# A change to a kernel

A Trainium2 kernel in raw Bass. Each change is traced through the code before it is run; then its result is given, and at the end why.

## The inputs

From the reference program:

~~~python
D_MODEL = 1024
BATCH = 1
SEQ = 512
DEPTH = 1
GRID_W = 64
CTX_LEN = 256
NORM_EPS = 1e-6
N_MOD = 6
NA_HEADS = 16
NA_HEAD_DIM = 64
NA_WIDTH = NA_HEADS * NA_HEAD_DIM
NA_KH = 8
NA_KW = 16
ROPE_BASE = 10000.0
SSD_WIDTH = 2 * D_MODEL
SSD_HEAD_DIM = 64
SSD_HEADS = SSD_WIDTH // SSD_HEAD_DIM
SSD_GROUPS = 4
SSD_STATE = 128
SSD_CONV = 5
SSD_CHUNK = 128
SSD_XBC = SSD_WIDTH + 2 * SSD_GROUPS * SSD_STATE
N_EXPERTS = 16
EXPERT_FF = 2048
EC_CAPACITY_FACTOR = 2
IN_COLS = 3 * NA_WIDTH + SSD_WIDTH + SSD_XBC + 2 * SSD_HEADS + 2 * D_MODEL
RW_HEADS = 8
RW_HEAD_DIM = 64
RW_DIM = RW_HEADS * RW_HEAD_DIM
W_LORA = 64
A_LORA = 64
G_LORA = 128
GN_EPS = 64e-5
MLA_HEADS = 8
QK_NOPE = 64
QK_ROPE = 32
V_HEAD = 64
Q_LORA = 384
KV_LORA = 256
ROPE_THETA = 10000.0
Q_BLOCK = 128
N_GROUPS = 4
EXPERTS_PER_GROUP = 8
N_EXPERTS_2 = N_GROUPS * EXPERTS_PER_GROUP
TOP_K = 2
D_EXPERT = 256
EXPERT_BLOCK = 256
RW_COLS = 3 * RW_DIM + W_LORA + A_LORA + G_LORA
GATE_COLS = 2 * D_MODEL
def setup_inputs(seed=0):
    out = dict(first_inputs(seed))
    for name, value in second_inputs(seed + 1).items():
        if name != "x":
            out[name + "_2"] = value
    return out
def setup_inputs(seed=0):
    import zlib
    import numpy as np
    out = dict(_drawn_inputs(seed))
    spreads = {}
    factors = {'norm_post_ffn': 3.226,
     'na_rpb': 6.68,
     'rw_w_up_2': 30.433,
     'rw_k_k_2': 20.048,
     'rw_k_a_2': 12.867,
     'rw_gn_w_2': 20.608,
     'rw_gn_b_2': 23.609,
     'mla_g_qa_2': 4.077,
     'mla_g_kva_2': 4.847,
     'moe_b_group_2': 17.904,
     'moe_b_router_2': 19.22,
     'final_norm_g_2': 7.696,
     'ffn_norm_g_2': 5.316}
    for name, (base, spread) in spreads.items():
        noise = np.random.default_rng([zlib.crc32(name.encode()), seed]).standard_normal(out[name].shape)
        drawn = base * np.exp(spread * noise) if base else spread * noise
        out[name] = jnp.asarray(drawn.astype(out[name].dtype))
    for name, factor in factors.items():
        out[name] = (out[name] * factor).astype(out[name].dtype)
    return out
~~~

## The kernel

This version passes the check below. Parts that the changes do not touch are left out, as marked.

~~~python
from contextlib import ExitStack, nullcontext
import numpy as np
import concourse.bass as bass
from concourse import mybir
P = 128
D = 1024
KD = D // P
L = 512
LT = L // P
CTX = 256
CT_TILES = CTX // P
EPS = 1e-6
# ... lines 13 to 298 left out
    def turn(self, pe, after=None):
# ... lines 300 to 380 left out
def project(k, label, w, kt, width, n_chunks, groups, evacuate=None, engine="vector", link_steps=0, buffers=(), ahead=None, then=None, first=None, side=None, also=None):
    nc = k.nc
    ctx, sb, ps, sem = stage(k, label)
    with ctx:
# ... lines 385 to 439 left out
        def take(eng):
# ... lines 441 to 443 left out
            with (eng.Fori(0, pairs) if side is None else nullcontext(0)) as i:
                link = Steps(eng, out_step, i * (2 * per * link_steps))
                for b in range(2):
                    for g, (_, _, rows, cols, place) in enumerate(groups(wt[b], 2 * i + b)):
# ... lines 448 to 451 left out
                        elif engine == "vector":
# ... lines 453 to 482 left out
def halved_project(k, label, w, kt, width, n_chunks, x, sums, extra, out, by_tokens, ahead, then=None, also=None, squash=False, merge=None):
# ... lines 484 to 487 left out
    with ctx:
        wt = [ahead.buffer(b, kt, width) for b in range(2)]
        loaded, before, coming = ahead.loaded, ahead.count, ahead.pending
# ... lines 491 to 510 left out
        def _(sp):
# ... lines 512 to 516 left out
            for u in range(units):
                for b in range(2):
# ... lines 519 to 526 left out
                    elif then is not None:
# ... lines 528 to 937 left out
        @block.scalar
        def _(act):
            act.preload_act_table(ACT.Exp)
            def weights(u):
                b = u % 2
                for hp in range(2):
                    act.wait_ge(topped, 2 * u + hp + 1)
                    act.activation(p[:, b, hp, :], score[:, b, hp, :], ACT.Exp, scale=-1.0, bias=top[:, b, hp:hp + 1],
                                   accum_out=total[:, b, hp:hp + 1]).then_inc(exped, 1)
            weights(0)
            weights(1)
            for u in range(len(units)):
                act.wait_ge(flipped, u + 1)
                if u >= 2:
                    act.wait_ge(valued, u - 1)
                act.activation(pT[:, u % 2].rearrange("p h n -> p (h n)"), flip[:, :, :].rearrange("p h n -> p (h n)"), ACT.Copy).then_inc(flip_taken, 1)
                if u + 2 < len(units):
                    weights(u + 2)
        @block.vector
        def _(dve):
            link = Steps(dve, dve_step)
            def highest(u):
                pair, i = units[u]
                b = u % 2
                dve.wait_ge(scored, u + 1)
                link(dve.tensor_reduce(low[:, b, :], score[:, b, :, N_LOC:N_KEY], AX.X, ALU.min))
                for hp in range(2):
                    h = 2 * pair + hp
                    dve.wait_ge(tabled, 2 * (h // BIAS_HEADS + 1))
                    dve.tensor_tensor_reduce(score[:, b, hp, 0:N_LOC], score[:, b, hp, 0:N_LOC], table(h, i), 1.0, low[:, b, hp:hp + 1],
                                             ALU.add, ALU.min, top[:, b, hp:hp + 1]).then_inc(topped, 1)
            def normalise(u):
                b = u % 2
                dve.wait_ge(exped, 2 * (u + 1))
                link(dve.reciprocal(inv[:, b, :], total[:, b, :]))
                for hp in range(2):
                    dve.tensor_scalar(p[:, b, hp, :], p[:, b, hp, :], inv[:, b, hp:hp + 1], None, ALU.mult).then_inc(normed, 1)
            def take(u):
                pair, i = units[u]
                dve.wait_ge(valued, u + 1)
                dve.tensor_copy(q[:, pair, i * P:(i + 1) * P], out[:, u % 2, 0:P]).then_inc(taken, 1)
            highest(0)
            highest(1)
            for u in range(len(units)):
                normalise(u)
                if u >= 2:
                    take(u - 2)
                if u + 2 < len(units):
                    highest(u + 2)
            take(len(units) - 2)
            take(len(units) - 1)
            dve.wait_ge(taken, len(units))
N_SEG = LT + CT_TILES
CONV_TILES = (20, 21, 22, 23, 16, 17, 18, 19) + tuple(range(16))
CONV_ROWS_FROM = 4
CONV_CHUNK = 2
CONV_CHUNKS = XBC_T // CONV_CHUNK
CONV_SLOTS = 4
class ConvWeights:
    def __init__(self, k):
        self.k, self.scope, self.slots = k, ExitStack(), []
        self.loaded = [k.semaphore(f"conv_loaded{n}") for n in range(CONV_SLOTS)]
        self.early = ExitStack()
    def place(self, scope, name, n, side):
        tile = scope.enter_context(self.k.nc.sbuf_tensor(name, [P, n, KD, CONV_CHUNK * P], F32, side=side))
        self.slots += [tile[:, i] for i in range(n)]
    def load(self, sp, c):
        col = COL_XBC + CONV_TILES[CONV_CHUNK * c] * P
        source = self.k.dram["w_in"][0].rearrange("(k p) n -> p k n", p=P)[:, :, col:col + CONV_CHUNK * P]
        sp.dma_start(self.slots[c % CONV_SLOTS], source).then_inc(self.loaded[c % CONV_SLOTS], 16)
    def start(self, chunks, moves=()):
        ctx, sb, ps, sem = stage(self.k, f"conv_start{chunks.start}")
        with ctx:
            block = ctx.enter_context(self.k.nc.Block(no_gpsimd_drain=True))
            @block.sync
            def _(sp):
                for dst, src, loaded in moves:
                    sp.dma_start(dst, src).then_inc(loaded, 16)
                for c in chunks:
                    self.load(sp, c)
    def free(self):
        self.k.clear(self.loaded)
        self.early.close()
MIX_FIRST = 5
MIX_ROWS = 4
MIX_UNITS = LT * SSD_G
HG = SSD_H // SSD_G
def steps_and_conv(k, hT, hcT, steps_in, weights, vec, taps, work, dt, a, decays, mix_rows, bcT, b_rows, bc_rows, xs, xsc):
    nc = k.nc
    ctx, sb, ps, sem = stage(k, "conv")
    n = N_SEG * 64
    w_dt, bias, a_log, steps_loaded = steps_in
    raw, pos, u, w1, ln, eq, den = (work[:, 2, i * n:(i + 1) * n] if i < 5 else work[:, 3, (i - 5) * n:(i - 4) * n] for i in range(7))
    xw = work[:, 0, :].rearrange("p (b n) -> p b n", n=L)
    xcw = work[:, 1, 0:4 * CTX].rearrange("p (b n) -> p b n", n=CTX)
    with ctx:
        main, side = ps("main", [P, 2, 512]), ps("side", [P, 2, 512])
        flip, flip_c = ps("flip", [P, 2, 512]), ps("flip_c", [P, 2, 512])
        prod, sums = flip[:, 1, :], (flip[:, 0, :], flip_c[:, 0, :], flip_c[:, 1, :])
        dec, cum_rows = decays
        stepsT = work[0:64, 3, 2 * n:2 * n + L + CTX]
        cumT = work[0:32, 3, 2 * n:2 * n + 2 * L].rearrange("h (d n) -> h d n", d=2)
        products_T, steps_taken = sem("products_T"), sem("steps_taken")
        rows_summed, rows_taken, rows_stored, ended = (sem(x) for x in ("rows_summed", "rows_taken", "rows_stored", "ended"))
        product_ready, step, exp_in, exp_out, ln_in, a_ready, sums_ready, decays_ready = (
            sem(x) for x in ("product_ready", "step", "exp_in", "exp_out", "ln_in", "a_ready", "sums_ready", "decays_ready"))
        main_ready, main_taken, side_ready, side_taken = (sem(x) for x in ("main_ready", "main_taken", "side_ready", "side_taken"))
        silued, silued_c, flipped, flip_taken = (sem(x) for x in ("silued", "silued_c", "flipped", "flip_taken"))
        back_rows, shares = sb("back_rows", [P, HG, P]), sb("shares", [P, 2, HG, P])
        fall = work[:, 2:4, :].rearrange("p a (b h l) -> p (a b) h l", h=HG, l=P)
        alike = work[:, 1, 4 * CTX:4 * CTX + 4 * P].rearrange("p (b d l) -> p b d l", d=2, l=P)
        plain = work[:, 1, 4 * CTX + 4 * P:4 * CTX + 6 * P].rearrange("p (b l) -> p b l", l=P)
        cum = a[:, :, :].rearrange("p t h -> p (t h)").rearrange("p (m h) -> p m h", h=SSD_H)
        rows_loaded = [sem(f"rows_loaded{b}") for b in range(MIX_ROWS)]
        back_loaded, back_fallen, fallen, decayed = (sem(x) for x in ("back_loaded", "back_fallen", "fallen", "decayed"))
        alike_taken = sem("alike_taken")
        alike_ready, alike_masked, ahead_shared, shared, mixed = (sem(x) for x in ("alike_ready", "alike_masked", "ahead_shared", "shared", "mixed"))
        mix_stored = [sem(f"mix_stored{b}") for b in range(2)]
        block = ctx.enter_context(nc.Block(no_gpsimd_drain=True))
        R = CONV_ROWS_FROM
        N_TILES = len(CONV_TILES)
        def falls_at(i):
            return [i - MIX_FIRST] if 0 <= i - MIX_FIRST < MIX_UNITS else []
        def alike_at(i):
            first = i - 2 * SSD_G
            if 0 <= first < 2:
                return [2 * first, 2 * first + 1]
            return [first + 2] if 2 <= first < MIX_UNITS - 2 else []
        def convolved(i):
            tile = CONV_TILES[i]
            return bcT[:, tile - 16, :] if tile >= 16 else xw[:, i % 4, :]
        def rows_of(i):
            tile = CONV_TILES[i]
            return (b_rows, bc_rows, (tile - 16) * P) if tile >= 16 else (xs, xsc, tile * P)
        @block.sync
        def _(sp):
            groups = cum_rows.rearrange("d t (g h) l -> (d t g) (h l)", h=HG)
            def rows_of_unit(d, u):
                return groups[d * MIX_UNITS + u:d * MIX_UNITS + u + 1, :].to_broadcast([P, HG * P])
            def load_rows(u):
                if u >= MIX_ROWS:
                    sp.wait_ge(mixed, u - MIX_ROWS + 1)
                sp.dma_start(fall[:, u % MIX_ROWS].rearrange("p h l -> p (h l)"), rows_of_unit(0, u)).then_inc(rows_loaded[u % MIX_ROWS], 16)
            def load_back(u):
                if u:
# ... lines 1083 to 1094 stand in the diff
                if done > R:
                    sp.wait_ge(side_ready, done - R)
                weights.load(sp, c)
                if c == CONV_SLOTS + 1:
                    sp.wait_ge(rows_stored, 16)
                    for u in range(MIX_ROWS):
# ... lines 1101 to 1108 stand in the diff
            for u in range(2 * (CONV_CHUNKS - CONV_SLOTS - 3), MIX_UNITS):
                keep_mix(u)
            for b in range(2):
                sp.wait_ge(mix_stored[b], 16 * (MIX_UNITS // 2))
        @block.gpsimd
        def _(pool):
            def mask_alike(u):
                pool.wait_ge(alike_taken, u + 1)
                if u >= 2:
                    pool.wait_ge(shared, u - 1)
                for d, name in enumerate(("upto", "from")):
                    pool.tensor_tensor(alike[:, u % 2, d], plain[:, u % 2], k.const(name), ALU.mult).then_inc(alike_masked, 1)
            def share_ahead(u):
                c, g = u // SSD_G, u % SSD_G
                pool.wait_ge(alike_masked, 2 * (u + 1))
                if u >= 2:
                    pool.wait_ge(mix_stored[u % 2], 16 * (u // 2))
                pool.tensor_tensor(shares[:, u % 2], alike[:, u % 2, 0].unsqueeze(1).to_broadcast([P, HG, P]),
                                   dt[:, c, g * HG:(g + 1) * HG].unsqueeze(2).to_broadcast([P, HG, P]), ALU.mult).then_inc(ahead_shared, 1)
            def mix(u):
                pool.wait_ge(shared, u + 1)
# ... lines 1130 to 1145 stand in the diff
                c, g = u // SSD_G, u % SSD_G
                pe.wait_ge(silued, 2 * SSD_G)
                pe.wait_ge(side_taken, i - R)
                pe.matmul(side[:, (i + 1) % 2, n * P:(n + 1) * P], bcT[:, g, c * P:(c + 1) * P], bcT[:, SSD_G + g, c * P:(c + 1) * P], start=True,
                          stop=True).then_inc(alike_ready, 1)
            def step_products():
                pe.wait_ge(steps_loaded, 16 * 5)
                for bank, src, width in ((flip, hT, L), (flip_c, hcT, CTX)):
                    for j in range(KD):
                        last = pe.matmul(bank[0:64, 0, 0:width], w_dt[:, j, :], src[:, j, :], start=(j == 0), stop=(j == KD - 1))
                    last.then_inc(products_T, 1)
            def step_rows():
                pe.wait_ge(steps_taken, 2)
                for t in range(N_SEG):
                    last = pe.transpose(prod[:, t * 64:(t + 1) * 64], stepsT[:, t * P:(t + 1) * P], k.const("ident", 64)[:, 0:64])
                last.then_inc(product_ready, 1)
            def step_sums():
                pe.wait_ge(a_ready, 1)
                for i, names in enumerate((("upto", "from"), ("after", "before"), ("ones", "ones"))):
                    for d, name in enumerate(names):
                        last = pe.matmul(sums[i][:, d * N_SEG * 32:(d + 1) * N_SEG * 32].rearrange("p (t h) -> p t h", h=32), k.const(name),
                                         a[:, :, d * 32:(d + 1) * 32], start=True, stop=True)
                last.then_inc(sums_ready, 1)
                for d, (bank, name) in enumerate(((prod, "upto"), (side[:, 1, :], "from"))):
                    for t in range(LT):
                        last = pe.matmul(bank[0:32, t * P:(t + 1) * P], a[:, t, d * 32:(d + 1) * 32], k.const(name), start=True, stop=True)
                    last.then_inc(rows_summed, 1)
            def project_tile(i):
                c, m = i // CONV_CHUNK, i % CONV_CHUNK
                w = weights.slots[c % CONV_SLOTS]
                if m == 0:
                    pe.wait_ge(weights.loaded[c % CONV_SLOTS], 16 * (c // CONV_SLOTS + 1))
                if i >= 2:
                    pe.wait_ge(main_taken, i - 1)
                for j in range(KD):
                    last = pe.matmul(main[:, i % 2, :], w[:, j, m * P:(m + 1) * P], hT[:, j, :], start=(j == 0), stop=(j == KD - 1))
                last.then_inc(main_ready, 1)
                if i >= R:
                    if i == R + 1:
                        pe.wait_ge(rows_taken, 2)
                    if i >= R + 2:
                        pe.wait_ge(side_taken, i - R - 1)
                    if alike_at(i - 1):
                        pe.wait_ge(alike_taken, alike_at(i - 1)[-1] + 1)
                    for j in range(KD):
                        last = pe.matmul(side[:, i % 2, 0:CTX], w[:, j, m * P:(m + 1) * P], hcT[:, j, :], start=(j == 0), stop=(j == KD - 1))
                    last.then_inc(side_ready, 1)
            def turn(i):
                if i == R:
                    pe.wait_ge(decays_ready, 1)
                if i >= R + 2:
                    pe.wait_ge(flip_taken, 2 * (i - R - 1))
                pe.wait_ge(silued, i + 1)
                pe.wait_ge(silued_c, i - R + 1)
                for t in range(LT):
                    pe.transpose(flip[:, i % 2, t * P:(t + 1) * P], convolved(i)[:, t * P:(t + 1) * P], k.const("ident"))
                for t in range(CT_TILES):
                    last = pe.transpose(flip_c[:, i % 2, t * P:(t + 1) * P], xcw[:, i % 4, t * P:(t + 1) * P], k.const("ident"))
                last.then_inc(flipped, 1)
            step_products()
            for i in range(N_TILES):
                project_tile(i)
                if i == 0:
                    step_rows()
                if i == R - 1:
                    step_sums()
                for n_at, u in enumerate(alike_at(i)):
                    alike_products(i, n_at, u)
                if i > R:
                    turn(i - 1)
            turn(N_TILES - 1)
        @block.scalar
        def _(act):
            def silu(i):
                tile = CONV_TILES[i]
                b = vec[:, V_CONVB + tile:V_CONVB + tile + 1]
                act.wait_ge(main_taken, i + 1)
                act.activation(convolved(i), convolved(i), ACT.Silu, bias=b).then_inc(silued, 1)
            def silu_c(i):
                if i >= R:
# ... lines 1226 to 1264 left out
            def take_alike(i, n, v):
                act.wait_ge(alike_ready, alike_at(i)[-1] + 1)
# ... lines 1267 to 1269 left out
            for i in range(N_TILES):
# ... lines 1271 to 1275 left out
                for n_at, v in enumerate(alike_at(i)):
# ... lines 1277 to 1283 left out
        def _(dve):
# ... lines 1285 to 1340 left out
            for i in range(1, N_TILES):
# ... lines 1342 to 1347 left out
                for v in alike_at(i):
# ... lines 1349 to 1355 left out
def ssd_scan(k, xs, xsc, cT, b_rows, bc_rows, dec, mix_rows, y, then):
# ... lines 1357 to 1370 left out
    MIXES = 4
    with ctx:
        state = sb("state", [P, 2, SSD_G, GW])
        xde = sb("xde", [P, 2, GW])
        mix = sb("mix", [P, MIXES, HG, P])
# ... lines 1376 to 1389 left out
        def _(sp):
            for q in range(MIX_UNITS):
                if q >= MIXES:
                    sp.wait_ge(diag_ready, q - MIXES + 1)
                sp.dma_start(mix[:, q % MIXES].rearrange("p h l -> p (h l)"), mix_rows[q]).then_inc(mix_loaded[q % MIXES], 16)
# ... lines 1395 to 1421 left out
        def _(pe):
            for n, (main, d, c, g) in enumerate(units):
# ... lines 1424 to 1432 left out
                if main:
# ... lines 1434 to 1436 left out
                    if d == 0:
# ... lines 1438 to 1441 left out
                        for h in range(HG):
                            last = pe.matmul(yd[:, q % 2, h * 64:(h + 1) * 64], mix[:, q % MIXES, h, :], xs[:, c, g * GW + h * 64:g * GW + (h + 1) * 64],
# ... lines 1444 to 1600 left out
def gated_branch(k, label, w_gate, hT, w, feats, inT, uT, add, ahead, spaces, then=None, from_tiles=False):
    nc = k.nc
    gate_sums, gate_extra, sums, extra, product = spaces
    with ExitStack() as outer:
# ... lines 1605 to 1607 left out
        def merge(eng, link, merged, t, m, n):
            tokens = slice(t * L // 2, (t + 1) * L // 2)
            for i in range(m, m + n):
# ... lines 1611 to 1614 left out
                elif add:
# ... lines 1616 to 1684 left out
def first_mixer(k, x_in, dump=None):
# ... lines 1686 to 1698 left out
    with ExitStack() as outer:
        uT = tile(outer, "uT", [P, KD, L])
        conv_weights = ConvWeights(k)
        with ExitStack() as mid:
# ... lines 1703 to 1709 left out
            with ExitStack() as s:
# ... lines 1711 to 1748 left out
                with ExitStack() as s2:
# ... lines 1750 to 1761 left out
                    conv_weights.place(early, "conv_early", CONV_SLOTS // 2, "right")
                    conv_weights.start(range(CONV_SLOTS // 2), steps_moves)
# ... lines 1764 to 1767 left out
            with ExitStack() as s:
# ... lines 1769 to 1774 left out
                with ExitStack() as s1:
# ... lines 1776 to 1778 left out
                    mix_rows = nc.dram_tensor("ssd_mix_rows", [MIX_UNITS, P, HG * P], F32, kind="Internal").ap()
                    bcT = tile(s1, "bcT", [P, 2 * SSD_G, L])
                    b_rows, bc_rows = tile(s1, "b_rows", [P, LT, 512]), tile(s1, "bc_rows", [P, CT_TILES, 512])
                    with ExitStack() as s2:
                        conv_weights.place(s2, "conv_late", CONV_SLOTS // 2, "left")
                        conv_weights.start(range(CONV_SLOTS // 2, CONV_SLOTS))
# ... lines 1785 to 1896 left out
def stream_experts(k, ring, x, rstd, rank, gate, scale_cols, shift_cols, out):
# ... lines 1898 to 1903 left out
    with ctx:
# ... lines 1905 to 1926 left out
        def _(sp):
            for n in range(EC_SLOTS, len(ring.order)):
# ... lines 1929 to 1931 left out
                elif q == EC_Q - 1:
# ... lines 1933 to 3671 left out
~~~

## The check

Each version is built for the chip and then run in the instruction-level simulator with its race detector on. The run must end, and the outputs must be finite and agree with the reference within bounds. A version can fail by a data race, a semaphore race, a deadlock, NaN or inf, wrong values, a read of memory that it has not written, or a refusal by the build. The simulator fills memory that was never written with NaN and refuses most reads of bytes that still belong to an earlier tile.

## Change 1, to the kernel above

~~~diff
--- before.py
+++ after.py
@@ -1083,12 +1083,12 @@
                     sp.wait_ge(fallen, u)
                 sp.dma_start(back_rows[:, :, :].rearrange("p h l -> p (h l)"), rows_of_unit(1, u)).then_inc(back_loaded, 16)
             def keep_mix(u):
-                if u + 3 < MIX_UNITS:
-                    load_back(u + 3)
                 sp.wait_ge(mixed, u + 1)
                 sp.dma_start(mix_rows[u], shares[:, u % 2].rearrange("p h l -> p (h l)")).then_inc(mix_stored[u % 2], 16)
                 if u + MIX_ROWS < MIX_UNITS:
                     load_rows(u + MIX_ROWS)
+                if u + 2 < MIX_UNITS:
+                    load_back(u + 2)
             for c in range(CONV_SLOTS, CONV_CHUNKS):
                 done = CONV_CHUNK * (c - CONV_SLOTS + 1)
                 sp.wait_ge(main_ready, done)
@@ -1101,8 +1101,6 @@
                         load_rows(u)
                     load_back(0)
                     load_back(1)
-                if c == CONV_SLOTS + 2:
-                    load_back(2)
                 if c > CONV_SLOTS + 2:
                     for u in range(2 * (c - CONV_SLOTS - 3), 2 * (c - CONV_SLOTS - 2)):
                         keep_mix(u)
@@ -1130,16 +1128,11 @@
                 pool.wait_ge(decayed, u + 1)
                 pool.tensor_tensor(shares[:, u % 2], shares[:, u % 2], fall[:, u % MIX_ROWS], ALU.mult).then_inc(mixed, 1)
             for i in range(N_TILES):
-                behind = len(alike_at(i - 1)) < 2
-                if not behind:
-                    for u in alike_at(i - 1):
-                        mix(u)
+                for u in alike_at(i - 1):
+                    mix(u)
                 for u in alike_at(i):
                     mask_alike(u)
                     share_ahead(u)
-                if behind:
-                    for u in alike_at(i - 1):
-                        mix(u)
         @block.tensor
         def _(pe):
             def alike_products(i, n, u):
~~~

### Trace

1. The hunks in order.
 - Sync, `keep_mix`: `load_back(u + 3)`, which came before the wait on `mixed`, is gone. `load_back(u + 2)` now comes last, after the store and `load_rows`. This touches `back_rows`, `back_loaded`, `fallen`, `mixed`, `mix_stored`, `rows_loaded`.
 - Sync, chunk loop: `load_back(2)` at `c == CONV_SLOTS + 2` is gone.
 - Pool loop: `mix` of `alike_at(i - 1)` always comes before `mask_alike` and `share_ahead` of `alike_at(i)`. This touches `shares`, `alike`, `fall`, `mixed`, `alike_masked`, `ahead_shared`.

2. Constants. LT = 4 and the four SSD groups give `MIX_UNITS = 16`. `CONV_TILES` has 24 entries, so CONV_CHUNKS = 12 and N_TILES = 24. `falls_at(i)` is `[i - 5]`: unit 0 at i=5, unit 1 at 6, unit 2 at 7, unit 3 at 8, unit 15 at 20. `alike_at(8) = [0, 1]`, `alike_at(9) = [2, 3]`, `alike_at(10) = [4]`, and then one per trip up to `alike_at(21) = [15]`.

3. Is every back row still loaded exactly once and in order? Chunk c=5 issues `load_back(0)` and `load_back(1)`. `keep_mix(u)` for u=0..13 issues units 2..15. The units kept are 0,1 at c=7, then 2,3 at c=8, up to 8,9 at c=11. The tail starts at 2*(12-4-3)=10 and runs to 15. The total is 16 loads, each adding 16 to `back_loaded`. The count is unchanged.

4. Is `back_rows` overwritten while still read? It is one buffer, and `load_back(u)` still executes `sp.wait_ge(fallen, u)` for u>0. For u=2 this demands two finished falls, as before. No new overwrite arises, because the wait travels with the load.

5. Does Pool's new order need something that comes later? At i=9 and i=10 the old branch already mixed first, since `alike_at(8)` and `alike_at(9)` have length 2.
 - The first altered trip is i=11. Before, it ran mask(5), share(5), mix(4). Now it runs mix(4), mask(5), share(5).
 - mix(4) waits for `shared` 5 and `decayed` 5. Its own front share was made at i=10 by `share_ahead(4)`. Unit 5's share is not an operand of mix(4).
 - A middle trip, i=15, runs mix(8) and then share(9). `share_ahead(9)` waits `mix_stored[1]` ≥ 64, meaning units 1,3,5,7 are stored.
 - The last is i=22: mix(15), with `alike_at(22)` empty.
 - `alike` reuse is guarded by `shared` ≥ u-1 in `mask_alike`. `shares` reuse is guarded by `mix_stored`, which is raised only after the store's data has been handled; the Trainium skill's DMA page says the full 16 per DMA is the completion. Stores u and u-2 share a semaphore, but mix(u) comes after share(u), which waited for store u-2, so two such stores are never in flight together.
 - The Pool hunk therefore reuses nothing early.

6. Can sync still reach the load of unit 2's back rows? The loads of units 0 and 1 are at c=5. At c=6 there is now only the weight load. At c=7, `done = 8`. Sync waits for `main_ready` 8 and `side_ready` 4, loads chunk 7, and enters `keep_mix(0)`. Its first line is `sp.wait_ge(mixed, u + 1)`, that is `mixed` ≥ 1. Only after that wait, the store and `load_rows(4)` does `load_back(2)` run. So unit 2's back rows are not even requested before mix(0) has completed.

7. What does mix(0) need? Pool's `mix(0)` waits `shared` ≥ 1 and `decayed` ≥ 1, and comes at Pool trip 9. Before it, at trip 8, `mask_alike(0)` waits `alike_taken` ≥ 1 and `mask_alike(1)` waits `alike_taken` ≥ 2. `alike_taken` belongs to the scalar engine's `take_alike`, called under `for n_at, v in enumerate(alike_at(i))`; units 0 and 1 are therefore taken at scalar trip 8. It waits `alike_ready` ≥ 2, which the tensor engine raises at its trip 8. `shared` is raised by neither Pool, tensor nor sync in the printed code. Vector has the loop `for v in alike_at(i)`, where unit 0 also belongs to trip 8.

8. Where is unit 2's fall? Printed sync, Pool and tensor bodies raise none of `back_fallen`, `fallen` or `decayed`, and none of them calls `falls_at`. The work must sit in the scalar and vector loops, whose lines before their `alike_at` loops are left out. By `falls_at(7) = [2]`, unit 2's fall is scheduled at trip 7, and `falls_at(8) = [3]` puts unit 3 at trip 8. The exact waits cannot be read, but the fall must wait for its back rows, `back_loaded` ≥ 48 for unit 2, since the passing code relies on that semaphore alone for the load.

9. Does a cycle follow? If trip 7 of scalar or vector waits for `back_loaded` 48:
 - that engine cannot reach its trip 8;
 - on scalar this withholds `alike_taken` 1, and on vector it withholds `shared` 1;
 - either way Pool never completes mix(0), and `mixed` stays 0;
 - sync stays in `keep_mix(0)` and never issues `load_back(2)`, so `back_loaded` stays at 32.

 Either placement gives the same loop, because each engine runs its stream in order (the PSUM page of the Trainium skill calls the ScalarE and VectorE queues strict FIFO) and both need trip 8 for unit 0.

10. Did the earlier code avoid this? At c=6 it issued `load_back(2)` after `fallen` ≥ 2, which trips 5 and 6 supply. In `keep_mix(0)`, `load_back(3)` came before the `mixed` wait and needed only `fallen` ≥ 3, from trip 7. So units 2 and 3 reached trips 7 and 8 without any mix. The forward rows agree with this timing: `MIX_ROWS = 4` are loaded up front, and unit 4's row, first needed at trip 9, waits for `mixed` 1. The back stream now has only two such units against three falls scheduled before trip 8, the trip of the first share.

11. Could a hidden offset rescue it? It would need unit 2's back rows to be used after unit 0's share on both engines, at trip 8 or later. `falls_at` starting at `MIX_FIRST = 5` argues against that, but those lines are left out. For later units the lead suffices: fall(6) at trip 11 needs mix(4), whose share is at trip 10.

12. Weighing. The Pool reordering closes by the `shared`, `decayed` and `mix_stored` waits. The sync hunk leads to a circular wait: unit 2's back row needs `mixed` 1, which needs trip 8, which lies behind unit 2's fall at trip 7. It holds on every schedule if the hidden loops follow `falls_at`. The forecast is a deadlock, with sync stuck at `mixed` ≥ 1.

Verdict before the run: it deadlocks (chance of passing: 14 in 100).

### Result

The version deadlocked.

~~~text
DeadlockException: Deadlock detected!
simulate(): machine quiescent with 31 timeline(s) still parked — deadlock:
  core 0 I-3719: parked on SemWait { wait: SyncWait { sync_type: semaphore, id: 138, ant_name: Some("conv_mixed"), wait_mode: sem_ge_imm, wait_value: Some(1), wait_reg: None }, receive_overhead_ns: 0 }
  core 0 I-3819: parked on SemWait { wait: SyncWait { sync_type: semaphore, id: 133, ant_name: Some("conv_alike_taken"), wait_mode: sem_ge_imm, wait_value: Some(1), wait_reg: None }, receive_overhead_ns: 35 }
  core 0 I-4170: parked on SemWait { wait: SyncWait { sync_type: semaphore, id: 112, ant_name: Some("conv_silued"), wait_mode: sem_ge_imm, wait_value: Some(8), wait_reg: None }, receive_overhead_ns: 12 }
  core 0 I-4735: parked on SemWait { wait: SyncWait { sync_type: semaphore, id: 129, ant_name: Some("conv_back_loaded"), wait_mode: sem_ge_imm, wait_value: Some(48), wait_reg: None }, receive_overhead_ns: 8 }
[cut]
~~~

## Trying a fix

Step 9 found it: sync is parked at `conv_mixed` ≥ 1, Pool waits for `conv_alike_taken` 1, and `conv_back_loaded` never reaches 48. Back rows 2 and 3 must precede the first `mixed` wait. A lead of two likely fails again at unit 4. The list is cut.

~~~diff
--- before.py
+++ after.py
@@ -1088,6 +1088,6 @@
                 if u + MIX_ROWS < MIX_UNITS:
                     load_rows(u + MIX_ROWS)
-                if u + 2 < MIX_UNITS:
-                    load_back(u + 2)
+                if 0 < u < MIX_UNITS - 3:
+                    load_back(u + 3)
             for c in range(CONV_SLOTS, CONV_CHUNKS):
                 done = CONV_CHUNK * (c - CONV_SLOTS + 1)
@@ -1102,4 +1102,6 @@
                     load_back(0)
                     load_back(1)
+                if c in (CONV_SLOTS + 2, CONV_SLOTS + 3):
+                    load_back(c - CONV_SLOTS)
                 if c > CONV_SLOTS + 2:
                     for u in range(2 * (c - CONV_SLOTS - 3), 2 * (c - CONV_SLOTS - 2)):
~~~

Units 2 and 3 load at c = 6 and 7, before any `mixed` wait. `keep_mix(1)` to `keep_mix(12)` load units 4 to 15, so the total stays 16. Unit 4, due at trip 9, needs only mix(1), shared at trip 8, and later units have at least that lead. The `fallen` waits still guard the single buffer. The risk is a left-out wait that conflicts with the kept Pool order, which the first deadlock would have hidden. Chance of passing: 88 in 100.

The patched version passed the check.

The run confirms that the patched order ends and agrees with the reference; it was not run on a chip. The patch cures the fault and keeps the Pool order. It gives up the lead of two, and unit 3's load is again ahead of the first `mixed` wait. That unit 3 "must" be there, and that a lead of two fails at unit 4, are guesses at left-out lines. "needs only mix(1)" leaves out `sp.wait_ge(fallen, u)`.

## Why change 1 failed

The rule comes from the code: a load may not stand behind a wait that depends on the fall that needs it. Before the change, `load_back(2)` at c=6 and `load_back(3)` ahead of the `mixed` wait kept the back stream clear of that wait. A chip would hang too: the Trainium skill's page on debugging hangs names an unsatisfiable set of semaphore waits as a cause.

The trace in hindsight. Steps 6, 7 and 9 decided it. Steps 8 and 9 rested on left-out scalar and vector lines; the result bears out that unit 2's back rows are awaited before unit 0 is taken. Pool stopped even before `mix(0)`.

One sentence of step 11 claims too much: "For later units the lead suffices" was shown only for unit 6. In the failing version unit 3 needs `mixed` 2 and falls at trip 8, where unit 1 is shared; unit 4 needs `mixed` 3 and falls at trip 9, where unit 2 is shared. Those two have no lead in whole trips. The patched version gives both an earlier load, but no run shows whether they would hang without it.

To carry over. When a prefetch is moved behind a wait on a later stage in the same queue, count how many units the consumer must take before that stage can first complete, and check that at least that many loads are issued ahead of the wait. Make the same count for each later wait in the stream.
